# A change to a kernel

A Trainium2 kernel in Tile. Each change is traced through the code before it is run; then its result is given, and at the end why.

## The inputs

From the reference program:

~~~python
D_MODEL = 1024
BATCH = 1
SEQ = 256
DEPTH = 2
HEAD_DIM = 64
EPS = 1e-6
N_BRANCH = 3
CONV_WIDTH = D_MODEL
CONV_KERNEL = 31
RET_HEADS = 4
RET_QK_DIM = D_MODEL // RET_HEADS
RET_V_DIM = 2 * RET_QK_DIM
RET_CHUNK = 128
RET_THETA = 10000.0
ATTN_HEADS = D_MODEL // HEAD_DIM
ATTN_KV_HEADS = 4
ATTN_WINDOW = 128
ATTN_BLOCK = 128
ROPE_THETA = 500000.0
ROPE_DIM = HEAD_DIM // 4
IN_SPLITS = (
    2 * CONV_WIDTH,
    CONV_WIDTH,
    RET_HEADS * RET_QK_DIM,
    RET_HEADS * RET_QK_DIM,
    RET_HEADS * RET_V_DIM,
    RET_HEADS * RET_V_DIM,
    ATTN_HEADS * HEAD_DIM,
    ATTN_KV_HEADS * HEAD_DIM,
    ATTN_KV_HEADS * HEAD_DIM,
    ATTN_HEADS * HEAD_DIM,
    N_BRANCH * D_MODEL,
)
IN_WIDTH = sum(IN_SPLITS)
D_MIX = D_MODEL
N_Q_HEADS = 8
N_KV_HEADS = 2
GQA_GROUP = N_Q_HEADS // N_KV_HEADS
D_ATTN = N_Q_HEADS * HEAD_DIM
D_KV = N_KV_HEADS * HEAD_DIM
WINDOW = 128
ATT_BLOCK = 128
N_BUCKETS = 32
MAX_DISTANCE = 128
D_CONV = D_MIX // 4
CONV_WIDTH_2 = 3
def setup_inputs(seed=0):
    out = dict(first_inputs(seed))
    for name, value in second_inputs(seed + 1).items():
        if name != "x":
            out[name + "_2"] = value
    return out
def setup_inputs(seed=0):
    import zlib
    import numpy as np
    out = dict(_drawn_inputs(seed))
    spreads = {}
    factors = {'conv_b': 4.766,
     'conv_ln_g': 7.603,
     'conv_ln_b': 8.0,
     'q_norm_g': 8.0,
     'k_norm_g': 8.0,
     'attn_sink': 8.0,
     'norm1_g_2': 6.029,
     'norm2_g_2': 8.0,
     'q_norm_g_2': 8.0,
     'k_norm_g_2': 8.0,
     'attn_sink_2': 22.073,
     'sgu_b_2': 8.0,
     'out_norm_g_2': 6.944}
    for name, (base, spread) in spreads.items():
        noise = np.random.default_rng([zlib.crc32(name.encode()), seed]).standard_normal(out[name].shape)
        drawn = base * np.exp(spread * noise) if base else spread * noise
        out[name] = __import__('jax').numpy.asarray(drawn.astype(out[name].dtype))
    for name, factor in factors.items():
        out[name] = (out[name] * factor).astype(out[name].dtype)
    return out
~~~

## The kernel

This version passes the check below. Parts that the changes do not touch are left out, as marked.

~~~python
import math
from contextlib import ExitStack, nullcontext
import concourse.bass as bass
import concourse.tile as tile
from concourse import mybir
from concourse._compat import with_exitstack
F32 = mybir.dt.float32
F32R = mybir.dt.float32r
BF16 = mybir.dt.bfloat16
U32 = mybir.dt.uint32
I32 = mybir.dt.int32
AF = mybir.ActivationFunctionType
ALU = mybir.AluOpType
AX = mybir.AxisListType
PSUM = bass.MemoryType.PSUM
DRAM = bass.MemoryType.DRAM
P = 128
T = 256
D = 1024
KT = 8
DEPTH = 2
EPS = 1e-6
NEG = -1e30
RET_H = 4
LEAD = 420
MIX_ORDER = "0s12c3"
ORDER = False
PEER_NS, PEER_NI, ACT_T, AHEAD = 40, 12, 0, 2
UNORM = 2
HOLD, MARK = 2, 7
RAW_BUFS, HI_BUFS, LO_BUFS = 2, 3, 2
CONV_FIRST, CONV_STEP, TAPS, ADA_FIRST = 20, 4, 4, 38
W_IN_SLABS = (["ak", "av"] + [f"{n}{i}" for n in ("aq", "ag", "rq", "rk") for i in range(4)]
              + [f"{n}{i}" for n in ("cv", "rv", "rg") for i in range(8)]
              + [f"{n}{i}" for n in ("cg", "g0_", "g1_", "g2_") for i in range(4)])
@with_exitstack
def two_blocks_kernel(ctx: ExitStack, tc: tile.TileContext, ins: dict, out: bass.AP, stages=None):
    nc = tc.nc
    stages = stages or (("h", 0), ("h", 1), ("m", 0), ("p", 0), ("m", 1), ("p", 1))
    glob = ctx.enter_context(tc.tile_pool(name="glob", bufs=1))
    wpool = ctx.enter_context(tc.tile_pool(name="wpool", bufs=2))
    def const(name, shape, dt=F32, src=None, pool=glob):
        t = pool.tile(shape, dt, tag=name, name=name, bufs=1)
        nc.sync.dma_start(t, ins[name] if src is None else src)
        return t
    ident = const("ident", [P, P])
    ones_d = glob.tile([P, P], F32, tag="ones_d", name="ones_d")
    nc.vector.memset(ones_d, 1.0 / D)
    eps_c = glob.tile([P, 1], F32, tag="eps_c", name="eps_c")
    nc.vector.memset(eps_c, EPS)
    xT = glob.tile([P, KT, T], F32, tag="xT", name="xT")
    with tc.high_priority(offset=4 * LEAD):
        for k2 in range(KT // 2):
            nc.sync.dma_start(xT[:, 2 * k2:2 * k2 + 2, :], ins["xT"][:, 2 * k2:2 * k2 + 2, :])
    upool = ctx.enter_context(tc.tile_pool(name="upool", bufs=1))
    rinv = glob.tile([P, T], F32, tag="rinv", name="rinv")
    h_hi = glob.tile([P, KT, T], F32R, tag="h_hi", name="h_hi")
    h_lo = glob.tile([P, KT, T], F32R, tag="h_lo", name="h_lo")
    uid = [0]
    def nm(base):
        uid[0] += 1
        return f"{base}_{uid[0]}"
    def split(hi, lo, src):
        return nc.scalar.copy(hi, src), nc.vector.tensor_tensor(lo, src, hi.bitcast(F32), op=ALU.subtract)
    after = [None, None, 0, 0]
    def slab(src):
        with tc.high_priority(offset=LEAD):
            raw = wpool.tile([P, KT, 256], F32, tag="raw", name=nm("raw"), bufs=RAW_BUFS)
            nc.sync.dma_start(raw, src)
            hi = wpool.tile([P, KT, 256], F32R, tag="hi", name=nm("hi"), bufs=HI_BUFS)
            lo = wpool.tile([P, KT, 256], F32R, tag="lo", name=nm("lo"), bufs=LO_BUFS)
            with ExitStack() as es:
                after[2] += 1
                if after[0] is not None and HOLD < after[2] < HOLD + 5:
                    es.enter_context(tc.issue_after(after[0]))
                    es.enter_context(tc.issue_after(after[1]))
                nc.scalar.copy(hi, raw)
                nc.vector.tensor_tensor(lo, raw, hi.bitcast(F32), op=ALU.subtract)
        return hi, lo
    def mm_T(ps, w, act, k0=0, k1=KT):
        wh, wl = w
        ah, al = act
        for ct in range(2):
            c = slice(ct * P, (ct + 1) * P)
            for kt in range(k0, k1):
                s, e = kt == k0, kt == k1 - 1
                nc.tensor.matmul(ps[:, ct, :], wh[:, kt, c], ah[:, kt, :], start=s, stop=False)
                nc.tensor.matmul(ps[:, ct, :], wh[:, kt, c], al[:, kt, :], start=False, stop=False)
                m = nc.tensor.matmul(ps[:, ct, :], wl[:, kt, c], ah[:, kt, :], start=False, stop=e)
        return m
    def mm_R(ps, w, act):
        wh, wl = w
        ah, al = act
        for tt in range(2):
            c = slice(tt * P, (tt + 1) * P)
            for kt in range(KT):
                nc.tensor.matmul(ps[:, tt, :], ah[:, kt, c], wh[:, kt, :], start=kt == 0, stop=False)
                nc.tensor.matmul(ps[:, tt, :], ah[:, kt, c], wl[:, kt, :], start=False, stop=False)
                nc.tensor.matmul(ps[:, tt, :], al[:, kt, c], wh[:, kt, :], start=False, stop=kt == KT - 1)
    def u_tiles(dt=F32R):
        return [upool.tile([P, KT, T], dt, tag=t, name=nm(t)) for t in ("uh", "ul")]
    def rsqrt_wide(tmp, v, scale, r=None):
        t = tmp()
        r = tmp() if r is None else r
        nc.scalar.activation(t, v, AF.Sqrt, bias=eps_c, scale=scale)
        nc.vector.reciprocal(r, t)
        nc.vector.tensor_scalar(t, v, -0.5 * scale, -0.5 * EPS, op0=ALU.mult, op1=ALU.add)
        nc.vector.tensor_tensor(t, t, r, op=ALU.mult)
        nc.vector.tensor_tensor(t, t, r, op=ALU.mult)
        nc.vector.scalar_tensor_tensor(r, t, 1.5, r, op0=ALU.add, op1=ALU.mult)
        return r
    def rsqrt_small(pool, v, n, scale=1.0):
        ve, y, t = [pool.tile([P, 8], F32, tag=f"rs{i}", name=nm(f"rs{i}"))[:, :n] for i in range(3)]
        nc.vector.tensor_scalar(ve, v, scale, EPS, op0=ALU.mult, op1=ALU.add)
        nc.vector.tensor_scalar(y.bitcast(I32), ve.bitcast(I32), 1, None, op0=ALU.logical_shift_right)
        nc.vector.tensor_scalar(y.bitcast(I32), y.bitcast(I32), -1.0, float(0x5F3759DF), op0=ALU.mult, op1=ALU.add)
        for _ in range(3):
            nc.vector.scalar_tensor_tensor(t, ve, -0.5, y, op0=ALU.mult, op1=ALU.mult)
            nc.vector.tensor_tensor(t, t, y, op=ALU.mult)
            nc.vector.scalar_tensor_tensor(y, t, 1.5, y, op0=ALU.add, op1=ALU.mult)
        return y
    class Norm:
        def __init__(self, stage, ps, tmp, rt):
            self.ps, self.tmp, self.rt = ps, tmp, rt
            self.g, self.shift = gain(*stage)
            self.u = u_tiles()
        def acc(self, k2):
            with tc.high_priority(offset=LEAD + 100):
                self._acc(k2)
        def end(self):
            with tc.high_priority(offset=LEAD + 100):
                self._end()
            return self.u
        def _acc(self, k2):
            sq = self.tmp()
            nc.scalar.activation(sq, xT[:, 2 * k2:2 * k2 + 2, :], AF.Square)
            for k in range(2):
                nc.tensor.matmul(self.ps, ones_d, sq[:, k, :], start=(k2 == 0 and k == 0),
                                 stop=(k2 == KT // 2 - 1 and k == 1))
            for kt in (2 * k2, 2 * k2 + 1):
                g = self.g[:, kt:kt + 1]
                hi = self.u[0][:, kt, :]
                nc.scalar.activation(hi, xT[:, kt, :], AF.Copy, scale=g)
                nc.vector.scalar_tensor_tensor(self.u[1][:, kt, :], xT[:, kt, :], g, hi.bitcast(F32),
                                               op0=ALU.mult, op1=ALU.subtract)
        def _end(self):
            g, shift = self.g, self.shift
            r = rsqrt_wide(self.rt, self.ps, 1.0, rinv)
            for k2 in range(KT // 2):
                h = self.tmp()
                for k in range(2):
                    kt = 2 * k2 + k
                    nc.vector.scalar_tensor_tensor(h[:, k, :], xT[:, kt, :], g[:, kt:kt + 1], r,
                                                   op0=ALU.mult, op1=ALU.mult)
                    if shift is None:
                        a, d = split(h_hi[:, kt, :], h_lo[:, kt, :], h[:, k, :])
                    else:
                        sh = shift[:, kt:kt + 1]
                        a = nc.scalar.activation(h_hi[:, kt, :], h[:, k, :], AF.Identity, bias=sh)
                        d = nc.vector.scalar_tensor_tensor(h_lo[:, kt, :], h[:, k, :], sh, h_hi[:, kt, :].bitcast(F32),
                                                           op0=ALU.add, op1=ALU.subtract)
                    if kt == MARK:
                        after[:3] = [a.ins, d.ins, 0]
    def shift_bias(ps, pool, w, sh2):
        for ct in range(2):
            for kt in range(KT):
                for i in range(2):
                    nc.tensor.matmul(ps[:, ct, 0:2], w[i][:, kt, ct * P:(ct + 1) * P], sh2[:, kt, :],
                                     start=kt == 0 and i == 0, stop=kt == KT - 1 and i == 1)
        b = pool.tile([P, 2], F32, tag="sb", name=nm("sb"))
        nc.vector.tensor_reduce(b, ps[:, :, 0:2], axis=AX.X, op=ALU.add)
        return b
    rbc = rinv[:, None, :].to_broadcast([P, 2, T])
    def head_norm_R(pool, p, n, tag, nb, sqtag, sqb):
        qn = pool.tile([P, n, 64], F32, tag=tag, name=nm("qn"), bufs=nb)
        nc.scalar.copy(qn, p)
        sq = pool.tile([P, n, 64], F32, tag=sqtag, name=nm("hsq"), bufs=sqb)
        nc.scalar.activation(sq, qn, AF.Square)
        ss = pool.tile([P, 8], F32, tag="hss", name=nm("hss"))
        nc.vector.tensor_reduce(ss[:, :n], sq, axis=AX.X, op=ALU.add)
        r = rsqrt_small(pool, ss[:, :n], n, 1.0 / 64)
        nc.vector.tensor_tensor(qn, qn, r[:, :, None].to_broadcast([P, n, 64]), op=ALU.mult)
        return qn
    drp = ctx.enter_context(tc.tile_pool(name="drp", bufs=1, space=DRAM))
    h_layers = [l for k, l in stages if k == "h"]
    stages_m = [l for k, l in stages if k == "m"]
    if stages_m:
        tb_dram = [drp.tile([P, 383], F32, tag=f"tb{h}", name=f"tb{h}") for h in range(8)]
        g_dram = [drp.tile([13, P, T, 8], F32, tag=f"gd{i}", name=f"gd{i}") for i in range(DEPTH)]
    mods = {}
    if stages_m:
        for l in stages_m:
            mods[l] = glob.tile([P, 48], F32, tag=f"mod{l}", name=f"mod{l}")
            nc.sync.dma_start(mods[l], ins["b_ada"][l])
    gains = {}
    for k, l in stages:
        src = {"h": "norm_g", "m": "norm1_g", "p": "norm2_g"}[k]
        gains[k, l] = glob.tile([P, KT], F32, tag=f"gain{k}{l}", name=f"gain{k}{l}")
# ... lines 199 to 202 left out
    def gain(k, l):
        g = gains[k, l]
        if k == "h":
            return g, None
        while ada[l]:
            ada[l].pop(0)()
        o = 0 if k == "m" else 24
        nc.vector.scalar_tensor_tensor(g, mods[l][:, o + 8:o + 16], 1.0, g, op0=ALU.add, op1=ALU.mult)
        sh = mods[l][:, o:o + 8]
        sh2 = shifts[k, l] = glob.tile([P, KT, 2], F32R, tag=f"sh{k}{l}", name=f"sh{k}{l}")
        split(sh2[:, :, 0], sh2[:, :, 1], sh)
        return g, sh
    def ada_units(l, pool, cact):
        for j in range(48):
            def unit(j=j):
                w = pool.tile([P, D], F32, tag="S", name=nm("ada"), bufs=2)
                nc.sync.dma_start(w, ins["w_ada"][l, j])
                t = pool.tile([P, 1], F32, tag="adt", name=nm("adt"))
                nc.vector.scalar_tensor_tensor(w, w, 1.0, cact, op0=ALU.mult, op1=ALU.mult, accum_out=t)
                nc.vector.tensor_tensor(mods[l][:, j:j + 1], mods[l][:, j:j + 1], t, op=ALU.add)
            yield unit
    def toeplitz(pool, psum):
        relb = pool.tile([P, 1024], F32, tag="S", name="relb", bufs=2)[:32].rearrange("p (h c) -> p h c", h=8)
        ow = pool.tile([P, 1024], F32, tag="S", name="ow", bufs=2)
# ... lines 227 to 230 left out
        for h in range(8):
            pb = psum.tile([P, 512], F32, tag="sc", name=nm("ptb"), bufs=2)
            nc.tensor.matmul(pb[:, :383], relb[:, h, :], oneh, start=True, stop=True)
            row = pool.tile([P, 512], F32, tag="X", name=nm("row"), bufs=3)
            nc.vector.scalar_tensor_tensor(row[:, :383], pb[:, :383], 8.0, outw, op0=ALU.mult, op1=ALU.add)
            nc.scalar.dma_start(tb_dram[h], row[:, :383])
    def first_block(layers, following):
        with ExitStack() as bx:
            cp = bx.enter_context(tc.tile_pool(name="b1c", bufs=1))
            wk = bx.enter_context(tc.tile_pool(name="b1w", bufs=2))
            ps = bx.enter_context(tc.tile_pool(name="b1ps", bufs=2, space=PSUM))
# ... lines 242 to 244 left out
            if stages_m:
                cact = wk.tile([P, D], F32, tag="c_rows", name=nm("c_rows"), bufs=1)
# ... lines 247 to 250 left out
            norm = Norm(stages[0], ps.tile([P, 2, T], F32, tag="tr", name=nm("st"), bufs=2)[:, 0, :],
                        lambda: wk.tile([P, 2, T], F32, tag="X", name=nm("nx"), bufs=3),
                        lambda: wk.tile([P, T], F32, tag="w256", name=nm("rt"), bufs=2))
# ... lines 254 to 264 left out
    def hybrid(l, wk, psp, cst, uu, follow, toep, ada):
        def cc(name, shape):
            t = wk.tile(shape, F32, tag=name, name=nm(name), bufs=1)
            nc.sync.dma_start(t, ins[name][l])
            return t
        b_gate = cc("b_gate", [P, 24])
# ... lines 271 to 280 left out
        BUFS = {"A": 3, "Q": 4, "S": 2, "V": 1, "B": 2, "O": 3, "G": 2, "H": 2, "W": 1, "X": 3, "Y": 2}
        def tl(tag, shape=(P, 2, T)):
            return wk.tile(list(shape), F32, tag=tag, name=nm(tag), bufs=BUFS[tag])
        def bank(tag="mm"):
            return psp.tile([P, 2, T], F32, tag=tag, name=nm(tag), bufs={"mm": 3, "sc": 2, "tr": 2, "o": 1}[tag])
        lgam = wk.tile([P, 8], F32, tag="lgam", name=nm("lgam"), bufs=1)
# ... lines 287 to 289 left out
        for i, g in enumerate((qgr, kgr)):
            pair = []
            for n in ("rope_c", "rope_s"):
                t = wk.tile([P, 2, 16], F32, tag=f"{n}{i}", name=nm("rp"), bufs=1)
# ... lines 294 to 298 left out
        conv = wk.tile([P, KT, T], F32, tag="conv", name=nm("conv"), bufs=1)
        taps = []
        convs = list(range(KT))
        seen = [CONV_FIRST]
        def after_slab():
            for _ in range(2):
                if ada and nslab[0] > ADA_FIRST:
                    ada.pop(0)()
            for _ in range(TAPS):
                if taps:
                    taps.pop(0)()
            nslab[0] += 1
            if convs and nslab[0] >= seen[0]:
                seen[0] += CONV_STEP
                conv_unit(convs.pop(0))
        def z(name, orient="T", act=None):
            w = slab(ins["w_in"][l, W_IN_SLABS.index(name)])
            p = bank()
            (mm_T if orient == "T" else mm_R)(p, w, act or hh)
            return p
        def conv_unit(c, act=None):
# ... lines 320 to 324 left out
            sg = wk.tile([P, T], F32, tag="sg", name=nm("sg"))
            nc.scalar.activation(sg, p[:, 1, :], AF.Sigmoid)
            v = wk.tile([P, T + 30], F32, tag="cv", name=nm("cv"), bufs=2)
# ... lines 328 to 331 left out
            def tap(k):
                if k == 0:
                    nc.vector.tensor_scalar(a, v[:, :T], dw[:, c, 0:1], cb[:, c:c + 1], op0=ALU.mult, op1=ALU.add)
                else:
                    nc.vector.scalar_tensor_tensor(a, v[:, k:k + T], dw[:, c, k:k + 1], a, op0=ALU.mult, op1=ALU.add)
            taps.extend([lambda k=k: tap(k) for k in range(31)])
        def conv_norm():
# ... lines 339 to 354 left out
            r = rsqrt_wide(lambda: wk.tile([P, T], F32, tag="w256", name=nm("rt")), pv[:, 0, :], 1.0)
# ... lines 356 to 363 left out
        def operand():
            ops[0] += 1
            return [wk.tile([P, KT, T], F32R, tag=t, name=nm(t), bufs=1) for t in ("op_hi", "op_lo")] if ops[0] % 2 \
                else u_tiles()
        def silu_gate(name, tag="H"):
            p = z(name)
            g = tl(tag)
            nc.scalar.activation(g, p, AF.Silu)
            after_slab()
            return g
        merged = []
        def project(name, ops, b, first):
            for s in range(4):
                pg = z(f"g{b}_{s}")
                sg = tl("Y")
                for k in range(2):
                    col = b * 8 + 2 * s + k
                    nc.scalar.activation(sg[:, k, :], pg[:, k, :], AF.Sigmoid, bias=b_gate[:, col:col + 1])
                after_slab()
                p = bank()
                if len(ops) == 1:
                    mm_T(p, slab(ins[name][l, s]), ops[0])
                else:
                    for ct in range(2):
                        w = slab(ins[name][l, 2 * s + ct])
                        wh, wl = [x.rearrange("p k (h c) -> p (k h) c", h=2) for x in w]
                        for kt in range(2 * KT):
                            ah, al = [x[:, kt % KT, :] for x in ops[kt // KT]]
                            e = kt == 2 * KT - 1
                            nc.tensor.matmul(p[:, ct, :], wh[:, kt, :], ah, start=kt == 0, stop=False)
                            nc.tensor.matmul(p[:, ct, :], wh[:, kt, :], al, start=False, stop=False)
                            nc.tensor.matmul(p[:, ct, :], wl[:, kt, :], ah, start=False, stop=e)
                after_slab()
                if first:
                    merged.append(tl("Q"))
                m = merged[s]
                if first:
                    nc.vector.tensor_tensor(m, p, sg, op=ALU.mult)
                else:
                    nc.vector.tensor_tensor(sg, p, sg, op=ALU.mult)
                    nc.gpsimd.tensor_tensor(m, m, sg, op=ALU.add)
        def qk_R(name, rope, gcol, dst):
            p = z(name, "R")
            qn = head_norm_R(wk, p.rearrange("p a (h d) -> p (a h) d", h=4), 8, "Q", BUFS["Q"], "W", BUFS["W"])
            v = qn.rearrange("p (a h) d -> p a h d", a=2)
            c = wk.tile([P, 2, 4, 16], F32, tag="rc", name=nm("rc"))
            s = wk.tile([P, 2, 4, 16], F32, tag="rsn", name=nm("rsn"))
            nc.vector.tensor_tensor(c, v[:, :, :, 0:16], rope[0][:, :, None, :].to_broadcast([P, 2, 4, 16]), op=ALU.mult)
            nc.vector.tensor_tensor(s, v[:, :, :, 0:16], rope[1][:, :, None, :].to_broadcast([P, 2, 4, 16]), op=ALU.mult)
            nc.vector.tensor_tensor(v[:, :, :, 0:8], c[:, :, :, 0:8], s[:, :, :, 8:16], op=ALU.subtract)
            nc.vector.tensor_tensor(v[:, :, :, 8:16], c[:, :, :, 8:16], s[:, :, :, 0:8], op=ALU.add)
            pt = bank("tr")
            for k in range(2):
                for tt in range(2):
                    nc.tensor.transpose(pt[:, k, tt * P:(tt + 1) * P],
                                        qn[:, tt * 4 + 2 * k:tt * 4 + 2 * k + 2, :].rearrange("p a d -> p (a d)"), ident)
            nc.scalar.activation(dst, pt, AF.Copy, scale=gcol[:, 0:1])
            after_slab()
            return dst
        def attn_pair(s, k, qT, kT, va, gate):
            m = 2 * s + k
            kk = m // 4
            sc = tl("S", (P, 4, T))
            mx = wk.tile([P, 2, 2], F32, tag="mx", name=nm("mx"), bufs=3)
            for par in range(2):
                off = 64 * par
                pb = bank("sc")
                for it in range(2):
                    nc.tensor.matmul(pb[:, it, :], qT[off:off + 64, k, it * P:(it + 1) * P],
                                     kT[off:off + 64, kk, :], start=True, stop=True)
                for it in range(2):
                    nc.vector.tensor_tensor_reduce(sc[:, 2 * par + it, :], pb[:, it, :], cst["mask1"][:, it, :], 0.125,
                                                   sink[:, m, par:par + 1], ALU.add, ALU.max,
                                                   mx[:, par, it:it + 1])
            nc.vector.tensor_scalar(mx, mx, -1.0, None, op0=ALU.mult)
            es = wk.tile([P, 2, 2], F32, tag="es", name=nm("es"), bufs=3)
            nc.vector.tensor_tensor(es, mx, sink[:, m, :, None].to_broadcast([P, 2, 2]), op=ALU.add)
            sm = wk.tile([P, 2, 2], F32, tag="sm", name=nm("sm"), bufs=3)
            for par in range(2):
                for it in range(2):
                    q = 2 * par + it
                    nc.scalar.activation(sc[:, q, :], sc[:, q, :], AF.Exp, bias=mx[:, par, it:it + 1],
                                         accum_out=sm[:, par, it:it + 1])
            nc.scalar.activation(es, es, AF.Exp)
            nc.vector.tensor_tensor(sm, sm, es, op=ALU.add)
            nc.vector.reciprocal(sm, sm)
            po = bank("o")
            for par in range(2):
                off = 64 * par
                kv = 2 * kk + par
                for it in range(2):
                    q = 2 * par + it
                    nc.vector.tensor_scalar(sc[:, q, :], sc[:, q, :], sm[:, par, it:it + 1], None, op0=ALU.mult)
                pt = bank("tr")
                for jt in range(2):
                    for it in range(2):
                        nc.tensor.transpose(pt[:, jt, it * P:(it + 1) * P],
                                            sc[:, 2 * par + it, jt * P:(jt + 1) * P], ident)
                pT = tl("B")
                nc.scalar.copy(pT, pt)
                for jt in range(2):
                    nc.tensor.matmul(po[off:off + 64, 0, :], va[:, jt, kv * 64:(kv + 1) * 64], pT[:, jt, :],
                                     start=jt == 0, stop=jt == 1)
            nc.vector.tensor_tensor(gate[:, k, :], po[:, 0, :], gate[:, k, :], op=ALU.mult)
        for c in range(UNORM):
            conv_unit(convs.pop(0), uu)
            after_slab()
        kT = qk_R("ak", ropes[1], kgc, wk.tile([P, 2, T], F32, tag="kT", name=nm("kT"), bufs=1))
        pvv = z("av", "R")
        va = wk.tile([P, 2, T], F32, tag="va", name=nm("va"), bufs=1)
        nc.scalar.copy(va, pvv)
        after_slab()
        aop = operand()
        def attn_s(s):
            qT = qk_R(f"aq{s}", ropes[0], qgc, tl("Q"))
            gate = silu_gate(f"ag{s}", "G")
            for k in range(2):
                attn_pair(s, k, qT, kT, va, gate)
            split(aop[0][:, 2 * s:2 * s + 2, :], aop[1][:, 2 * s:2 * s + 2, :], gate)
        rops = [None, None]
        def ret_head(h):
            if h % 2 == 0:
                rops[h // 2] = operand()
            rot = []
            for s in range(2):
                p = z(("rq", "rk")[s] + str(h))
                tc_ = tl("X")
                ts_ = tl("X")
                nc.vector.tensor_tensor(tc_, p, cst["cos_r"][:, None, :].to_broadcast([P, 2, T]), op=ALU.mult)
                nc.vector.tensor_tensor(ts_, p, cst["sin_r"][:, None, :].to_broadcast([P, 2, T]), op=ALU.mult)
                o = tl("A")
                nc.gpsimd.tensor_tensor(o[:, 0, :], tc_[:, 0, :], ts_[:, 1, :], op=ALU.subtract)
                nc.gpsimd.tensor_tensor(o[:, 1, :], tc_[:, 1, :], ts_[:, 0, :], op=ALU.add)
                rot.append(o)
                after_slab()
            v = tl("V", (P, 2, 512))
            for s in range(2):
                p = z(f"rv{2 * h + s}", "R")
                nc.scalar.copy(v[:, :, s * T:(s + 1) * T], p)
                after_slab()
            dec = tl("X")
            db = tl("X")
            nc.scalar.activation(dec, cst["dist_f"], AF.Exp, scale=lgam[:, h:h + 1])
            nc.scalar.activation(db, cst["dist_b"], AF.Exp, scale=lgam[:, 4 + h:5 + h])
            nc.gpsimd.tensor_tensor(dec, dec, db, op=ALU.mult)
            sT = tl("O")
            pb = bank("sc")
            for jt in range(2):
                for k in range(2):
                    nc.tensor.matmul(pb[:, jt, :], rot[1][:, k, jt * P:(jt + 1) * P], rot[0][:, k, :],
                                     start=k == 0, stop=k == 1)
            nc.vector.scalar_tensor_tensor(sT, pb, 1.0 / 16, dec, op0=ALU.mult, op1=ALU.mult)
            gates = [silu_gate(f"rg{2 * h + i}") for i in range(2)]
            o_sb = []
            for it in range(2):
                po = bank("sc").rearrange("p a b -> p (a b)")
                for jt in range(2):
                    nc.tensor.matmul(po, sT[:, jt, it * P:(it + 1) * P], v[:, jt, :], start=jt == 0, stop=jt == 1)
                st = wk.tile([P, 6], F32, tag="bst", name=nm("bst"))
                nc.vector.bn_stats(st, po)
                mv = wk.tile([P, 2], F32, tag="bmv", name=nm("bmv"))
                nc.vector.bn_aggr(mv, st)
                r = rsqrt_small(wk, mv[:, 1:2], 1)
                nb = wk.tile([P, 1], F32, tag="nb", name=nm("nb"))
                nc.vector.scalar_tensor_tensor(nb, mv[:, 0:1], -1.0, r, op0=ALU.mult, op1=ALU.mult)
                o = tl("O", (P, 512))
                nc.scalar.activation(o, po, AF.Identity, bias=nb[:, 0:1], scale=r[:, 0:1])
                o_sb.append(o)
            op = rops[h // 2]
            for d2 in range(2):
                pt = bank("tr")
                for k in range(2):
                    for it in range(2):
                        dt_ = 2 * d2 + k
                        nc.tensor.transpose(pt[:, k, it * P:(it + 1) * P], o_sb[it][:, dt_ * P:(dt_ + 1) * P], ident)
                nc.vector.tensor_tensor(gates[d2], pt, gates[d2], op=ALU.mult)
                c0 = 4 * (h % 2) + 2 * d2
                split(op[0][:, c0:c0 + 2, :], op[1][:, c0:c0 + 2, :], gates[d2])
        attn_s(0)
        attn_s(1)
        ret_head(0)
        attn_s(2)
        attn_s(3)
        ret_head(1)
        project("w_attn_out", [aop], 2, True)
        ret_head(2)
        ret_head(3)
        conv_norm()
        project("w_ret_out", rops, 1, False)
        if toep:
            toeplitz(wk, psp)
        cop = operand()
        for s in range(4):
            g = silu_gate(f"cg{s}")
            nc.vector.tensor_tensor(g, g, conv[:, 2 * s:2 * s + 2, :], op=ALU.mult)
            split(cop[0][:, 2 * s:2 * s + 2, :], cop[1][:, 2 * s:2 * s + 2, :], g)
        project("w_conv_out", [cop], 0, False)
        mop = operand()
        for s in range(4):
            split(mop[0][:, 2 * s:2 * s + 2, :], mop[1][:, 2 * s:2 * s + 2, :], merged[s])
        norm = follow and Norm(follow, bank("tr")[:, 0, :], lambda: tl("X"),
                               lambda: wk.tile([P, T], F32, tag="w256", name=nm("rt")))
        for s in range(4):
            p = bank()
            mm_T(p, slab(ins["w_out"][l, s]), mop)
            xs = xT[:, 2 * s:2 * s + 2, :]
            nc.vector.tensor_tensor(xs, xs, p, op=ALU.add)
            if norm:
                norm.acc(s)
        return norm and norm.end()
    def mix(l, uu, follow):
        with ExitStack() as bx:
            wk = bx.enter_context(tc.tile_pool(name=f"mx{l}", bufs=2))
            psp = bx.enter_context(tc.tile_pool(name=f"mxp{l}", bufs=2, space=PSUM))
            mod = mods[l]
            def cc(name, shape, src=None):
                t = wk.tile(shape, F32, tag=name, name=nm(name), bufs=1)
                nc.scalar.dma_start(t, ins[name][l] if src is None else src)
                return t
            BUFS = {"A": 3, "S": 4, "B": 4, "X": 4, "Y": 6}
            def tl(tag, shape=(P, 2, T)):
                return wk.tile(list(shape), F32, tag=tag, name=nm(tag), bufs=BUFS[tag])
            def bank(tag="mm"):
                return psp.tile([P, 2, T], F32, tag=tag, name=nm(tag), bufs={"mm": 3, "sc": 2, "tr": 2, "o": 1}[tag])
            qg = cc("q_norm_g2", [P, 1])
            kg = cc("k_norm_g2", [P, 1])
            sink = cc("attn_sink2", [P, 8])
            convw = cc("conv_w", [P, 2, 3])
            sguw = cc("sgu_w", [P, 4, P])
            sgub = cc("sgu_b", [P, 2, P])
            ong = cc("out_norm_g", [P, KT])
            causal = cc("causal", [P, P], src=ins["causal"])
            toep = wk.tile([P, 8, T], F32, tag="toep", name=nm("toep"), bufs=1)
            for h in range(8):
                src = tb_dram[h]
                nc.scalar.dma_start(toep[:, h, :], bass.AP(tensor=src.tensor, offset=src.offset + 127,
                                                         ap=[[382, P], [1, T]]))
            hh = (h_hi, h_lo)
            nslab = [0]
            def z(i, orient="T"):
                w = slab(ins["w_in2"][l, i])
                p = bank()
                (mm_T if orient == "T" else mm_R)(p, w, hh)
                return p
            def zu(i):
                w = slab(ins["w_in2"][l, i])
                b = shift_bias(bank("sc"), wk, w, shifts["m", l])
                p = bank()
                mm_T(p, w, uu)
                t = tl("Y")
                nc.vector.tensor_tensor(t, p, rbc, op=ALU.mult)
                return t, b
            def conv_in():
                ccs, b = zu(5)
                for c in range(2):
                    nc.scalar.activation(ccs[:, c, :], ccs[:, c, :], AF.Identity, bias=b[:, c:c + 1])
                ch, b = zu(6)
                zp = wk.tile([P, 2, T + 2], F32, tag="zp", name=nm("zp"), bufs=1)
                nc.vector.memset(zp[:, :, 0:2], 0.0)
                for c in range(2):
                    nc.vector.scalar_tensor_tensor(zp[:, c, 2:], ch[:, c, :], b[:, c:c + 1], ccs[:, c, :],
                                                   op0=ALU.add, op1=ALU.mult)
                return zp
            zp = conv_in()
            pkv = z(0, "R")
            va = wk.tile([P, 2, P], F32, tag="va", name=nm("va"), bufs=1)
            nc.scalar.copy(va, pkv[:, :, P:])
            ks = wk.tile([P, 2, P], F32, tag="ks", name=nm("ks"), bufs=1)
            nc.scalar.copy(ks, pkv[:, :, :P])
            kn = head_norm_R(wk, ks.rearrange("p a (h d) -> p (a h) d", h=2), 4, "A", 3, "X", 4)
            kT = wk.tile([P, T], F32, tag="kT", name=nm("kT"), bufs=1)
            pt = bank("tr")
            for tt in range(2):
                nc.tensor.transpose(pt[:, 0, tt * P:(tt + 1) * P],
                                    kn[:, 2 * tt:2 * tt + 2, :].rearrange("p a d -> p (a d)"), ident)
            nc.scalar.activation(kT, pt[:, 0, :], AF.Copy, scale=kg[:, 0:1])
            qTs = []
            for s in range(2):
                p = z(1 + s, "R")
                qn = head_norm_R(wk, p.rearrange("p a (h d) -> p (a h) d", h=4), 8, "A", 3, "X", 4)
                pt = bank("tr")
                for k in range(2):
                    for tt in range(2):
                        nc.tensor.transpose(pt[:, k, tt * P:(tt + 1) * P],
                                            qn[:, tt * 4 + 2 * k:tt * 4 + 2 * k + 2, :].rearrange("p a d -> p (a d)"),
                                            ident)
                qT = wk.tile([P, 2, T], F32, tag="qT", name=nm("qT"))
                nc.scalar.activation(qT, pt, AF.Copy, scale=qg[:, 0:1])
                qTs.append(qT)
            ysq = wk.tile([P, 4, T], F32, tag="ysq", name=nm("ysq"), bufs=1)
            mop = (wk.tile([P, KT, T], F32R, tag="op_hi", name=nm("op_hi"), bufs=1),
                   wk.tile([P, KT, T], F32R, tag="op_lo", name=nm("op_lo"), bufs=1))
            def attn_head(m, par, po):
                off = 64 * par
                hd = 4 * par + m
                sk = sink[:, hd:hd + 1]
                pb = bank("sc")
                q = qTs[m // 2][off:off + 64, m % 2, :]
                k = kT[off:off + 64, :]
                nc.tensor.matmul(pb[:, 0, :P], q[:, 0:P], k[:, 0:P], start=True, stop=True)
                nc.tensor.matmul(pb[:, 1, :], q[:, P:], k, start=True, stop=True)
                s = tl("S")
                mx = wk.tile([P, 2], F32, tag="mx", name=nm("mx"), bufs=4)
                nc.vector.tensor_tensor_reduce(s[:, 0, :P], pb[:, 0, :P], toep[:, hd, P:], 0.125, sk,
                                               ALU.add, ALU.max, mx[:, 0:1])
                nc.vector.tensor_tensor_reduce(s[:, 1, :], pb[:, 1, :], toep[:, hd, :], 0.125, sk,
                                               ALU.add, ALU.max, mx[:, 1:2])
                nc.vector.tensor_scalar(mx, mx, -1.0, None, op0=ALU.mult)
                es = wk.tile([P, 2], F32, tag="es", name=nm("es"), bufs=4)
                nc.vector.tensor_scalar(es, mx, sk, None, op0=ALU.add)
                sm = wk.tile([P, 2], F32, tag="sm", name=nm("sm"), bufs=4)
                nc.scalar.activation(s[:, 0, :P], s[:, 0, :P], AF.Exp, bias=mx[:, 0:1], accum_out=sm[:, 0:1])
                nc.scalar.activation(s[:, 1, :], s[:, 1, :], AF.Exp, bias=mx[:, 1:2], accum_out=sm[:, 1:2])
                nc.scalar.activation(es, es, AF.Exp)
                nc.vector.tensor_tensor(sm, sm, es, op=ALU.add)
                nc.vector.reciprocal(sm, sm)
                nc.vector.tensor_scalar(s[:, 0, :P], s[:, 0, :P], sm[:, 0:1], None, op0=ALU.mult)
                nc.vector.tensor_scalar(s[:, 1, :], s[:, 1, :], sm[:, 1:2], None, op0=ALU.mult)
                pt = bank("tr")
                nc.tensor.transpose(pt[:, 0, :P], s[:, 0, :P], ident)
                nc.tensor.transpose(pt[:, 0, P:], s[:, 1, :P], ident)
                nc.tensor.transpose(pt[:, 1, P:], s[:, 1, P:], ident)
                pT = tl("B")
                nc.scalar.copy(pT[:, 0, :], pt[:, 0, :])
                nc.scalar.copy(pT[:, 1, P:], pt[:, 1, P:])
                vh = slice(par * 64, (par + 1) * 64)
                nc.tensor.matmul(po[off:off + 64, 0, :], va[:, 0, vh], pT[:, 0, :], start=True, stop=False)
                nc.tensor.matmul(po[off:off + 64, 0, P:], va[:, 1, vh], pT[:, 1, P:], start=False, stop=True)
            def head(m):
                po = bank("o")
                for par in range(2):
                    attn_head(m, par, po)
                g = ong[:, m:m + 1]
                nc.scalar.activation(ysq[:, m, :], po[:, 0, :], AF.Square)
                nc.scalar.activation(mop[0][:, m, :], po[:, 0, :], AF.Copy, scale=g)
                nc.vector.scalar_tensor_tensor(mop[1][:, m, :], po[:, 0, :], g, mop[0][:, m, :].bitcast(F32),
                                               op0=ALU.mult, op1=ALU.subtract)
            def out_norm(src, k0, n):
# ... lines 702 to 708 left out
                r = rsqrt_wide(lambda: wk.tile([P, T], F32, tag="w256", name=nm("rt")), pst[:, 0, :], 8.0 / n)
# ... lines 710 to 717 left out
            def sgu():
                psv = z(3, "R")
                sv = psv.rearrange("p a (g c) -> p (a g) c", g=4)
                mu = wk.tile([P, 8], F32, tag="smu", name=nm("mu"), bufs=4)
                nc.vector.tensor_reduce(mu, sv, axis=AX.X, op=ALU.add)
                nc.vector.tensor_scalar(mu, mu, 1.0 / 64, None, op0=ALU.mult)
                vn = wk.tile([P, 8, 64], F32, tag="vn", name=nm("vn"), bufs=1)
# ... lines 725 to 727 left out
                var = wk.tile([P, 8], F32, tag="smu", name=nm("var"), bufs=4)
# ... lines 729 to 745 left out
            def conv():
                pcb = z(7)
                yc = tl("Y")
                for c in range(2):
                    nc.vector.tensor_scalar(yc[:, c, :], zp[:, c, 0:T], convw[:, c, 0:1], None, op0=ALU.mult)
                    for j in range(1, 3):
                        nc.vector.scalar_tensor_tensor(yc[:, c, :], zp[:, c, j:j + T], convw[:, c, j:j + 1],
                                                       yc[:, c, :], op0=ALU.mult, op1=ALU.add)
                nc.vector.tensor_tensor(yc, yc, pcb, op=ALU.mult)
                out_norm(yc, 4, 2)
# ... lines 756 to 765 left out
            ra = rsqrt_wide(lambda: wk.tile([P, T], F32, tag="ra", name=nm("ra")), pst[:, 0, :], 2.0)
            norm = follow and Norm(follow, bank("tr")[:, 0, :], lambda: tl("X"),
                                   lambda: wk.tile([P, T], F32, tag="w256", name=nm("rt")))
# ... lines 769 to 784 left out
    def peer(l, uu, follow):
        NS, NI = PEER_NS, PEER_NI
        GS = 2 * NI
        NGR = (P - GS) // 8
        with ExitStack() as bx:
            wk = bx.enter_context(tc.tile_pool(name=f"pr{l}", bufs=2))
            psp = bx.enter_context(tc.tile_pool(name=f"prp{l}", bufs=2, space=PSUM))
            mod = mods[l]
            def bank(tag="mm"):
                return psp.tile([P, 2, T], F32, tag=tag, name=nm(tag), bufs=2)
            iotaf = wk.tile([P, P], F32, tag="iotaf", name=nm("iotaf"), bufs=1)
            nc.scalar.dma_start(iotaf, ins["iota"])
            hh = (h_hi, h_lo)
            ab = wk.tile([P, 2, T], BF16, tag="ab", name=nm("ab"), bufs=1)
            w3 = wk.tile([P, 3, T], BF16, tag="w3", name=nm("w3"), bufs=1)
            w3f = wk.tile([P, T], F32, tag="w3f", name=nm("w3f"), bufs=1)
            acti = wk.tile([P, GS, T], F32, tag="acti", name=nm("acti"), bufs=1)
            actl = wk.tile([P, 2 * (NS - NI - 8), T], F32, tag="actl", name=nm("actl"), bufs=1)
            last = [None]
            def in_order():
                return tc.issue_after(last[0].ins) if ORDER and last[0] is not None else nullcontext()
            def down(b2, dst):
                w = slab(ins["down"][l, b2])
                ps = bank()
                with in_order():
                    last[0] = mm_T(ps, w, hh)
                nc.scalar.activation(dst, ps, AF.Gelu)
            with ExitStack() as tx:
                tk = tx.enter_context(tc.tile_pool(name=f"tk{l}", bufs=2))
                tops = tk.tile([P, 2, 16, 16], F32, tag="tops", name=nm("tops"), bufs=1)
                topi = tk.tile([P, 2, 16, 16], U32, tag="topi", name=nm("topi"), bufs=1)
                topf = tk.tile([P, 2, 16, 16], F32, tag="topf", name=nm("topf"), bufs=1)
                bs = tk.tile([P, 2, 8, 16], F32, tag="bs", name=nm("bs"), bufs=1)
                bp = tk.tile([P, 2, 8, 16], U32, tag="bp", name=nm("bp"), bufs=1)
                def top16(vals, idx, src, work):
                    nc.vector.max(vals[:, 0:8], src)
                    nc.vector.max_index(idx[:, 0:8], vals[:, 0:8], src)
                    nc.vector.match_replace(work, vals[:, 0:8], src, -3.0e38)
                    nc.vector.max(vals[:, 8:16], work)
                    nc.vector.max_index(idx[:, 8:16], vals[:, 8:16], work)
                with tc.tile_pool(name=f"tt{l}", bufs=2) as tq:
                    for h in range(8):
                        w = slab(ins["w_pq"][l, h])
                        qT = tq.tile([P, 2, T], F32, tag="qT", name=nm("qT"))
                        if h < UNORM:
                            pb = psp.tile([P, 2, T], F32, tag="acc0", name=nm("pb"), bufs=1)
# ... lines 831 to 839 left out
                        sk = tq.tile([P, 2, P], F32, tag="sk", name=nm("sk"))
                        nc.scalar.dma_start(sk, ins["subk"][l, h])
                        pss = psp.tile([P, 4, P], F32, tag="g", name=nm("pss"))
# ... lines 843 to 846 left out
                        s = tq.tile([P, 4, P], F32, tag="s", name=nm("s"))
                        nc.scalar.copy(s, pss)
                        for p in range(2):
                            for tt in range(2):
                                wkk = tq.tile([P, P], F32, tag="mr", name=nm("mr"))
                                top16(tops[:, tt, 2 * h + p, :], topi[:, tt, 2 * h + p, :], s[:, p * 2 + tt, :], wkk)
                        cd = tq.tile([P, 2, 64], F32, tag="cd", name=nm("cd"))
# ... lines 854 to 859 left out
                        for tt in range(2):
                            cm = tq.tile([P, 64], F32, tag="cm", name=nm("cm"))
                            top16(bs[:, tt, h, :], bp[:, tt, h, :], cd[:, tt, :], cm)
                spare = u_tiles(F32)
                def saved(i):
                    t = spare[i // 4] if i < 8 else actl
                    k = 2 * (i % 4) if i < 8 else 2 * (i - 8)
                    return t[:, k:k + 2, :]
                for i in range(NI):
                    down(i, acti[:, 2 * i:2 * i + 2, :])
                dk = tx.enter_context(tc.tile_pool(name=f"dk{l}", bufs=2))
                nc.vector.tensor_copy(topf, topi)
                ti = [dk.tile([P, 2, P], I32, tag=f"ti{i}", name=nm("ti"), bufs=1) for i in range(2)]
                tf = [dk.tile([P, 2, P], F32, tag=f"tf{i}", name=nm("tf"), bufs=1) for i in range(3)]
                selb = dk.tile([P, 2, 2, P], BF16, tag="selb", name=nm("selb"), bufs=1)
# ... lines 875 to 887 left out
                jj = dk.tile([P, 16, P], BF16, tag="jj", name=nm("jj"), bufs=1)
                nc.scalar.copy(jj, iotaf[:, 0:16, None].to_broadcast([P, 16, P]))
                for tt in range(2):
                    res = dk.tile([P, 3, P], F32, tag="res", name=nm("res"))
                    for q in range(2):
                        tx_ = dk.tile([P, 16, 8, 16], BF16, tag="tx", name=nm("tx"))
                        nc.scalar.copy(tx_, topf[:, tt].rearrange("p (h q) j -> p q j h", q=2)[:, q, :, :, None]
                                       .to_broadcast([P, 16, 8, 16]))
                        eq = dk.tile([P, 16, P], BF16, tag="eq", name=nm("eq"))
# ... lines 897 to 901 left out
                    ex = dk.tile([P, 8, 16], F32, tag="ex", name=nm("ex"))
# ... lines 903 to 905 left out
                    se = dk.tile([P, 8], F32, tag="se", name=nm("se"))
# ... lines 907 to 910 left out
                    pt = psp.tile([P, 4, P], F32, tag="g", name=nm("ptr"))
# ... lines 912 to 915 left out
                    wr = dk.tile([P, P], F32, tag="wr", name=nm("wr"))
# ... lines 917 to 921 left out
            wu = bx.enter_context(tc.tile_pool(name=f"up{l}", bufs=2))
            NT = 8
            iota = wu.tile([P, P, NT], BF16, tag="iota", name=nm("iota"), bufs=1)
            nc.vector.tensor_copy(iota, iotaf[:, :, None].to_broadcast([P, P, NT]))
            stg = None
            for t8 in range(T // NT):
                tsl = slice(t8 * NT, (t8 + 1) * NT)
                oh = [wu.tile([P, P, NT], BF16, tag=g, name=nm("oh"), bufs=b)
# ... lines 930 to 941 left out
                if t8 % 2 == 0:
                    stg = wu.tile([P, NGR * 128], F32, tag="gt", name=nm("stg"), bufs=2).rearrange(
                        "p (g t b) -> p g t b", g=NGR, t=16)
                for q in range(NT // 4):
                    pg = psp.tile([P, 4, P], F32, tag="g", name=nm("pg"))
# ... lines 947 to 960 left out
            accs = [psp.tile([P, 512], F32, tag=f"acc{i}", name=nm("acc"), bufs=1) for i in range(4)]
            gtile = None
            wa_q = {}
            def late(b2):
# ... lines 965 to 967 left out
                else:
                    wa = wu.tile([P, 2, T], F32, tag="ua", name=nm("wa"), bufs=4)
                    down(b2, wa)
                if (2 * b2 - GS) % 8 == 0:
                    gtile = wu.tile([P, T, 8], F32, tag="gt", name=nm("gt"), bufs=2)
# ... lines 973 to 976 left out
            for b2 in range(64):
# ... lines 978 to 986 left out
                wah = wu.tile([P, 2, T], F32R, tag="ub", name=nm("wah"), bufs=2)
                wal = wu.tile([P, 2, T], F32R, tag="uc", name=nm("wal"), bufs=2)
# ... lines 989 to 1000 left out
            yR = wu.tile([P, 2, D], F32, tag="gt", name=nm("yR"), bufs=2)
# ... lines 1002 to 1004 left out
            norm = follow and Norm(follow, bank()[:, 0, :], lambda: wu.tile([P, 2, T], F32, tag="ua", name=nm("nx"), bufs=4),
                                   lambda: wu.tile([P, T], F32, tag="ud", name=nm("rt"), bufs=2))
            for c in range(KT):
                pt = psp.tile([P, 512], F32, tag="g", name=nm("pty"))
# ... lines 1009 to 1023 left out
def _layout(inputs):
    import numpy as np
    f = np.float32
    A = {k: np.asarray(v) for k, v in inputs.items()}
    o = {}
    def slabs(w):
        L, K, N = w.shape
        w = w.reshape(L, 8, 128, N // 256, 256)
        return np.ascontiguousarray(w.transpose(0, 3, 2, 1, 4))
    def cols(v):
        v = v.reshape(v.shape[:-1] + (-1, 128))
        return np.ascontiguousarray(np.swapaxes(v, -1, -2))
    def bc(v):
        return np.ascontiguousarray(np.broadcast_to(v[:, None], (v.shape[0], 128) + v.shape[1:]))
# ... lines 1038 to 1040 left out
    def angles(theta, half):
        inv = np.power(f(theta), -np.arange(half, dtype=f) / f(half)).astype(f)
        return (inv[:, None] * pos[None, :]).astype(f)
# ... lines 1044 to 1051 left out
    def jt(m):
        return np.ascontiguousarray(m.reshape(2, 128, 256).transpose(1, 0, 2).astype(f))
# ... lines 1054 to 1061 left out
    def s256(v, k):
        return v[k * 256:(k + 1) * 256]
# ... lines 1064 to 1082 left out
    for n in "qk":
        g = A[f"{n}_norm_g"]
        o[f"{n}g_row"] = bc(g[:, :16])
        o[f"{n}g_col"] = np.tile(np.concatenate([np.ones((2, 16), f), g[:, 16:]], 1), (1, 2))[:, :, None]
# ... lines 1087 to 1099 left out
    o["q_norm_g2"] = np.tile(A["q_norm_g_2"], (1, 2))[:, :, None]
    o["k_norm_g2"] = np.tile(A["k_norm_g_2"], (1, 2))[:, :, None]
# ... lines 1102 to 1130 left out
def kernel(**inputs):
# ... lines 1132 to 1136 left out
    for name, a in _layout(inputs).items():
        a = np.ascontiguousarray(a)
        arrays[f"in_{name}_dram"] = a
        args[name] = nc.dram_tensor(f"in_{name}_dram", a.shape, mybir.dt.from_np(a.dtype), kind="ExternalInput").ap()
    out = nc.dram_tensor("out_0_dram", (P, KT, T), F32, kind="ExternalOutput").ap()
# ... lines 1142 to 1147 left out
~~~

## The check

Each version is built for the chip and then run in the instruction-level simulator with its race detector on. The run must end, and the outputs must be finite and agree with the reference within bounds. A version can fail by a data race, a semaphore race, a deadlock, NaN or inf, wrong values, a read of memory that it has not written, or a refusal by the build. The simulator fills memory that was never written with NaN and refuses most reads of bytes that still belong to an earlier tile. Tile gives a tile its slot at its first write; tiles of one tag take their slots in the order in which the code first writes them, while other ready work may be reordered; a deadlock over slots is found when the kernel is built. The race detector takes semaphore waits and drains, with what follows from them, as order. Queue order serves between TensorE's matmuls and transposes, except in the row-tile case below; on another engine it does not order a compute instruction's write after an earlier compute instruction's read, whatever the distance. It also counts as data races, when nothing orders them, two engines on one PSUM bank and 32-partition quadrant, reads included; two matmuls from different row tiles of one tiling mode into one bank and quadrant; and two Pool instructions in which different Q7 cores both read or both write the same 16 partitions, the cores being counted from each operand's start partition. A wait on an engine's compute instruction covers its earlier compute instructions. Most reads of SBUF or PSUM bytes last written under another tensor's name are refused, padding included.

## Change 1, to the kernel above

~~~diff
--- before.py
+++ after.py
@@ -540,11 +540,12 @@
                 c0 = 4 * (h % 2) + 2 * d2
                 split(op[0][:, c0:c0 + 2, :], op[1][:, c0:c0 + 2, :], gates[d2])
         attn_s(0)
+        ret_head(0)
         attn_s(1)
-        ret_head(0)
+        ret_head(1)
         attn_s(2)
         attn_s(3)
-        ret_head(1)
+        ret_head(2)
         project("w_attn_out", [aop], 2, True)
         ret_head(2)
         ret_head(3)
~~~

### Trace

1. The diff has one hunk, in three places.
 - `ret_head(0)` moves ahead of `attn_s(1)`. It touches tags X, A, V, O, H, Y-free PSUM `mm`/`sc`/`tr`, and one `operand()` call.
 - `ret_head(1)` moves ahead of `attn_s(2)`. The tags are the same, and it makes no `operand()` call (h % 2 == 1).
 - A new `ret_head(2)` stands before `project("w_attn_out", ...)`, while the old `ret_head(2)` after it stays. Head 2 is therefore traced twice: six more slabs, six more `after_slab()` calls and one more `operand()` call.

2. First place: `ret_head(0)` now precedes `attn_s(1)`. Its operand is `rops[0]`, the first `operand()` call after `aop`. Is the previous owner of that tag still read? If the pair is `uh`/`ul`, the previous tile is `uu`, read in `conv_unit(convs.pop(0), uu)` over `range(UNORM)`, which is traced before `qk_R("ak", ...)`. Those reads do not need the new tile, so the slot comes free. `attn_s` takes Q, G, S, B and `ret_head` takes X, A, V, O, H; each temporary is consumed inside its own call. This place closes.

3. Second place: `ret_head(1)` writes columns from `c0 = 4 * (h % 2) + 2 * d2` = 4 and 6 of `rops[0]`, whose columns 0..3 head 0 wrote. The pair `rops[0]` is full, and nothing new is allocated. Closed.

4. Third place: the `operand()` calls counted by hand. `ops[0] % 2` picks `op_hi`/`op_lo` or `uh`/`ul`, each with bufs=1. The initial value of `ops` is left out, but only the alternation matters. Call the families E and F.
 - Before: `aop` E, `rops[0]` F, `rops[1]` E, `cop` F, `mop` E.
 - After: `aop` E, `rops[0]` F, first `rops[1]` E, second `rops[1]` F, `cop` E, `mop` F.

5. Does the first `ret_head(2)` block on `aop`? Its `split(op[0][:, c0:c0 + 2, :], ...)` is the first write of a new E pair, and that slot frees only after the last read of `aop`, in `project("w_attn_out", [aop], 2, True)`, traced later. That project needs slabs, `mm` banks, Y and four Q tiles. None of these is held by the blocked splits, which hold only the H gates. Ready work may be reordered ahead of them, so this wait alone need not form a cycle.

6. The second `ret_head(2)` runs `rops[h // 2] = operand()` again, so `rops[1]` now names a new F pair, and the E pair is read by no projection. `ret_head(2)` writes columns 0..3 of the new F pair and `ret_head(3)` writes 4..7. Its first write needs the single F slot, owned by `rops[0]`. The release of `rops[0]` depends on all its accessors.

7. Who reads `rops[0]` last? In `project("w_ret_out", rops, 1, False)`, `ah, al = [x[:, kt % KT, :] for x in ops[kt // KT]]`: kt 0..7 reads `rops[0]`, kt 8..15 reads `rops[1]`, for every s and ct.
 - First trip, s=0 ct=0: kt 0..7 can run, kt 8 needs the new F pair.
 - Middle trip, s=1 ct=1: the same.
 - Last trip, s=3 ct=1: kt 0..7 still reads `rops[0]`.
 So the new F pair waits for s=3 ct=1 kt=7.

8. Could reordering put every `rops[0]` read first? The `lo` tag has `LO_BUFS` = 2. Slab s=0 ct=0 keeps its `lo` until `wl[:, kt, :]` at kt=15, which needs `rops[1]`, and slab s=0 ct=1 does likewise. Both `lo` slots are then held, and the next slab in code order, `z("g1_1")`, cannot take one. Slabs for s=1..3 never load, and s=3 ct=1 never runs. PSUM says the same: `mm` has 3 banks, p of s=0, 1 and 2 would each stay unfinished, and pg of s=3 would have none.

9. The cycle is: write of new `rops[1]` → release of `rops[0]` → matmuls at s=3 → free `lo` slot → matmuls kt 8..15 at s=0 → write of new `rops[1]`. No schedule breaks it, since slots of one tag go in code order.

10. Remaining places: the extra `after_slab()` calls only bring ada, taps and `conv_unit` forward. `conv_norm` is left out, and nothing in the cycle depends on it. SBUF space does not grow, as every tag keeps its bufs.

11. Weighing: the certain fault is the slot cycle on the second F pair, independent of the hidden start value of `ops`. It stops the kernel before any value could be compared. The forecast is a deadlock over slots, found when the kernel is built.

Verdict before the run: it deadlocks (chance of passing: 2 in 100).

### Result

The version deadlocked.

~~~text
DeadlockException: Deadlock detected!
Tile b_gate_843_6735 (needed by I-6736, InstDMACopy from kernel.py::268) is waiting for a slot of tag 'b_gate' of pool 'b1w' (bufs=1); all of that tag's slots are held by b_gate_14_202.
Tile conv_ln_g_846_6741 (needed by I-6742, InstDMACopy from kernel.py::268) is waiting for a slot of tag 'conv_ln_g' of pool 'b1w' (bufs=1); all of that tag's slots are held by conv_ln_g_17_208.
Tile conv_ln_b_847_6743 (needed by I-6744, InstDMACopy from kernel.py::268) is waiting for a slot of tag 'conv_ln_b' of pool 'b1w' (bufs=1); all of that tag's slots are held by conv_ln_b_18_210.
Tile uh_469_3679 (needed by I-4237, InstTensorCopy from kernel.py::64) is waiting for a slot of tag 'uh' of pool 'upool' (bufs=1); all of that tag's slots are held by uh_107_778.
Tile H_599_4607 (needed by I-4608, InstActivation from kernel.py::371) is waiting for a slot of tag 'H' of pool 'b1w' (bufs=2); all of that tag's slots are held by H_520_4092, H_529_4163.
Tile lo_661_5070 (needed by I-5072, InstTensorTensor from kernel.py::78) is waiting for a slot of tag 'lo' of pool 'wpool' (bufs=2); all of that tag's slots are held by lo_651_4950, lo_654_5004.
Tile raw_672_5190 (needed by I-5191, InstDMACopy from kernel.py::69) is waiting for a slot of tag 'raw' of pool 'wpool' (bufs=2); all of that tag's slots are held by raw_659_5067, raw_669_5136.
Tile mm_662_5073 (needed by I-5074, InstMatmult from kernel.py::87) is waiting for a slot of tag 'mm' of pool 'b1ps' (bufs=3); all of that tag's slots are held by mm_598_4558, mm_607_4629, mm_648_4946.
Tile tr_631_4828 (needed by I-4829, InstMatmult from kernel.py::345) is waiting for a slot of tag 'tr' of pool 'b1ps' (bufs=2); all of that tag's slots are held by tr_629_4746, tr_630_4754.
Tile hi_670_5138 (needed by I-5140, InstTensorCopy from kernel.py::77) is waiting for a slot of tag 'hi' of pool 'wpool' (bufs=3); all of that tag's slots are held by hi_650_4949, hi_653_5003, hi_660_5069.
[cut]
~~~

## Trying a fix

Steps 6 to 9 found it: `uh_469`, the second `rops[1]` pair, waits on `uh_107`, which is `rops[0]`; `lo_651` and `lo_654` hold both `lo` slots. The message is cut. Dropping the later `ret_head(2)` completes the move; dropping the earlier one would undo it.

~~~diff
--- before.py
+++ after.py
@@ -548,5 +548,4 @@
         ret_head(2)
         project("w_attn_out", [aop], 2, True)
-        ret_head(2)
         ret_head(3)
         conv_norm()
~~~

Five `operand()` calls remain, alternating as before the change, and the slab count before `conv_norm` is restored. The new risk is that head 2's splits wait for `aop` until `project("w_attn_out", ...)` ends. They hold only two H gates, while that projection takes slabs, `mm` banks, Y and Q, so it can go ahead. No SBUF total grows. A hidden wait in a left-out line is the small doubt. Chance of passing: 90 in 100.

The patched version passed the check.

The pass confirms that the patch cures the fault: head 2 runs once, ahead of the projection, and its wait for `aop` closes no cycle. The moves of heads 0, 1 and 2 stay; only the repeated call goes, and no order is added. Dropping the earlier `ret_head(2)` instead would also leave one call, at the cost of head 2's move; the patched version was not run on a chip.

## Why change 1 failed

A slot is given at a tile's first write, in code order within a tag, and is freed only after all accessors of the tile that holds it. That comes from the check's text and from Tile. Before the change a single head-2 call protected these lines: it put `rops[1]` in the pair that `aop` leaves, so the two operands read together in `project("w_ret_out", rops, 1, False)` never shared a single-slot pair.

On a chip. The build stops while the instructions are being ordered, so no program exists and nothing reaches a chip.

The trace in hindsight. The forecast was right and by the real cause. Steps 4, 6, 7 and the `lo` argument of step 8 decided it. The pass of the patched version also bears out step 5: the wait of head 2's splits for `aop` forms no cycle by itself.

Step 8 is false in its PSUM picture: "p of s=0, 1 and 2 would each stay unfinished". The three `mm` banks are held by mm_598, mm_607 and mm_648. The first is by its place a gate of `ret_head(3)` waiting for H_599, the second likely the other gate, and only mm_648 is a project bank, of s=0. Its sentence "Slabs for s=1..3 never load" is false as well: by their place raw_659 and raw_669 are the first two slabs of s=1, and both hold `raw` slots, as hi_660 holds a `hi` slot. What the first of them cannot get is its `lo`, lo_661, and the cycle needs no more than that.

The result settles step 4's open start value: `rops[0]` is in the `uh` pair. Step 10 rested partly on the left-out `conv_norm`.

To carry over. When a call that allocates from alternating single-slot pairs is added or repeated, recount which pair each later operand receives, and check that no operand takes the pair of an earlier one whose last read waits, directly or over other slots, for the new operand.
